# A change to a kernel

A Trainium2 kernel in raw Bass. Each change is traced through the code before it is run; then its result is given, and at the end why.

## The inputs

From the reference program:

~~~python
D_MODEL = 2048
BATCH = 1
SEQ = 512
DEPTH = 1
DEC_BATCH = 8
DEC_SEQ = 4
PAST_LEN = 2048
PAGE_SIZE = 128
D_MIX = D_MODEL
N_GROUPS = 4
D_GROUP = D_MIX // N_GROUPS
HEAD_DIM = 64
N_HEADS_FOX = D_GROUP // HEAD_DIM
N_HEADS_SB = D_GROUP // HEAD_DIM
POOL_WINDOWS = (2, 4, 8, 16)
POOL_MAX = max(POOL_WINDOWS)
POOL_CH = D_GROUP // len(POOL_WINDOWS)
CONV_W = 4
LRU_BLOCKS = 8
LRU_BLOCK_DIM = D_GROUP // LRU_BLOCKS
LRU_C = 8.0
D_FF = 4 * D_MODEL
D_IN = 9 * D_GROUP + N_HEADS_FOX
QBLOCK = 128
FORGET_BIAS = 2.0
EPS = 1e-6
kernel_name = 'hybrid_pool_rglru_fox_stickbreak_step'
~~~

The reference program's inputs, by name, type and shape:

~~~text
x_prompt: float32 [1, 512, 2048]
x_sample: float32 [8, 4, 2048]
cache_fox_kv: float32 [1, 160, 128, 2, 8, 64]
cache_fox_logf: float32 [1, 160, 128, 8]
cache_sb_kv: float32 [1, 160, 128, 2, 8, 64]
state_pool: float32 [1, 8, 15, 512]
state_conv: float32 [1, 8, 3, 512]
state_lru: float32 [1, 8, 512]
page_table: int32 [8, 16]
norm1_g: float32 [1, 2048]
w_in: float32 [1, 2048, 4616]
pool_w: float32 [1, 4, 128, 128]
pool_scale: float32 [1, 512]
conv_w: float32 [1, 4, 512]
conv_b: float32 [1, 512]
lru_wa: float32 [1, 8, 64, 64]
lru_ba: float32 [1, 512]
lru_wx: float32 [1, 8, 64, 64]
lru_bx: float32 [1, 512]
lru_lambda: float32 [1, 512]
fox_bf: float32 [1, 8]
fox_q_g: float32 [1, 64]
fox_k_g: float32 [1, 64]
out_g: float32 [1, 2048]
w_out: float32 [1, 2048, 2048]
norm2_g: float32 [1, 2048]
w_up: float32 [1, 2048, 8192]
w_down: float32 [1, 8192, 2048]
~~~

## The kernel

This version passes the check below. Parts that the changes do not touch are left out, as marked.

~~~python
from contextlib import ExitStack
import numpy as np
import concourse.bass as bass
from concourse import mybir
F32 = mybir.dt.float32
F32R = mybir.dt.float32r
I32 = mybir.dt.int32
ALU = mybir.AluOpType
ACT = mybir.ActivationFunctionType
AX_X = mybir.AxisListType.X
P = 128
D_MODEL, D_GROUP, D_FF = 2048, 512, 8192
SEQ, DEC_BATCH, DEC_SEQ = 512, 8, 4
NEW = DEC_BATCH * DEC_SEQ
TOK = SEQ + NEW
HALF = TOK // 2
# ... lines 17 to 19 left out
PAGE, PAST = 128, 2048
PAGES = PAST // PAGE
POOL_PAGES = 160
HEADS, HEAD_DIM = 8, 64
PAIRS = HEADS // 2
KEYS = PAST + NEW
KT = D_MODEL // P
# ... lines 27 to 37 left out
UP_UNITS, DOWN_UNITS, ROW_PAIRS = 32, 48, 8
UNITS_MLP = UP_UNITS + DOWN_UNITS
HID_SLOTS, RING, RAW = 7, 4, 6
# ... lines 41 to 47 left out
OPENS += [HID_TILES + _x for _x in OPENS[:ROW_PAIRS]]
def window(s):
    return OPENS[s], OPENS[s + ROW_PAIRS]
HID_LOADS = window(DOWN_UNITS - 1)[1]
FIRST_TILES = window(0)[1]
def user_of(i):
# ... lines 54 to 65 stand in the diff
        return D_MODEL // 256
    k0, k1 = window(v - UP_UNITS)
    return k1 - k0
U_POOL, X_LRU, G_LRU, FQ, FK, FV, SQ, SK, SV = range(9)
Y_POOL, Y_LRU, Y_SB, Y_FOX = U_POOL, X_LRU, SQ, FQ
V_SLOTS, X_SLOTS = 4, 6
# ... lines 72 to 78 left out
for _name, _n in _W:
    PARAM[_name] = _at
    _at += _n
# ... lines 82 to 85 left out
for _name, _n in _K:
    CONST[_name] = _at
    _at += _n
# ... lines 89 to 92 left out
for _name, _n in _D:
    DCONST[_name] = _at
    _at += _n
N_DCONST = _at
def build_step(nc, xT, w_forget, weights, w_early, params, consts, dconsts, pool_w, lru_w, state_pool,
# ... lines 98 to 101 left out
    BASE = 16512
    A_CONST = BASE
    A_RAW = A_CONST + 8192 + 4096 + 2176
    A_PROJ = A_RAW + 6 * CHUNK * 4
# ... lines 106 to 108 left out
    def at(name, shape, dt, offset):
        return nc.alloc_sbuf_tensor_at(name, shape, dt, offset=offset)
    class Region:
        def __init__(self, start, end):
            self.next, self.end = start, end
        def take(self, name, shape, dt=F32):
# ... lines 115 to 117 left out
            assert self.next <= self.end, (name, self.next, self.end)
# ... lines 119 to 129 left out
    r.end += 4096
# ... lines 131 to 215 left out
    HALF_K = KT // 2
    A_N2 = A_PROJ + 8 * SLOT
    A_RES = A_PROJ + 4 * SLOT
    A_LINES = A_N2 + 8192
    A_XOP0 = A_LINES + 3 * HALF * 4
    XOP = 2 * HALF_K * HALF * 4
    A_UP_RAW = A_XOP0 + 2 * XOP
    A_UP_SUM = A_UP_RAW + RAW * 4096
    A_RING = BASE + XOP
    A_XOP6 = A_RING + 3 * 8192
    A_XOP = [A_XOP0, A_XOP0 + XOP, A_PROJ, A_PROJ + XOP, BASE, A_RES, A_XOP6]
# ... lines 227 to 232 stand in the diff
    A_SLOT = [A_RING, A_RING + 8192, A_RING + 2 * 8192, A_N2]
    ring = [at(f"ring{i}", [P, 2, 1024], F32R, A_SLOT[i]) for i in range(RING)]
    lines = at("lines", [P, 3, HALF], F32, A_LINES)
    hid_out = at("hid_out", [P, 7, 2, HALF], F32R, A_HID)
    hid_h, hid_f = hid_out[:, :, 0], hid_out[:, :, 1].bitcast(F32)
    ends_b = at("ends_b", [P, 2, HALF], F32, A_HID + 14 * HALF * 4)
    ends_a = at("ends_a", [P, 2, HALF], F32, A_XOP6 + XOP)
    HID = 14 * HALF * 4
    hid_in = [at(f"hid_in{o}", [P, n, HID_SLOTS, 2, HALF], F32R, a)
              for o, n, a in ((P1, 2, A_XOP0), (P6, 2, A_PROJ), (P7, 1, BASE), (P4, 1, A_RES), (P3, 1, A_XOP6))]
    IN_AT = {P1: (0, 0), P2: (0, 1), P6: (1, 0), P5: (1, 1), P7: (2, 0), P4: (3, 0), P3: (4, 0)}
    DOWN_AT = [A_UP_RAW + 3072 * i for i in range(RAW)] + [A_RING + 3072 * i for i in (6, 7)]
    down_raw = [at(f"down_raw{i}", [P, 768], F32, DOWN_AT[x]) for i, x in enumerate((5, 0, 3, 4, 6, 7, 1, 2))]
    down_sum = [at(f"down_sum{i}", [P, 768], F32, A_UP_RAW + 3072 * (RAW + i)) for i in range(2)]
    down_ring = [at(f"down_ring{i}", [P, 2, 768], F32R, (A_RING + 6144 * i) if i < RING - 1 else A_N2) for i in range(RING)]
# ... lines 248 to 252 left out
    bank = ctx.enter_context(nc.psum_tensor("bank", [P, 8, 512], F32))
# ... lines 254 to 355 left out
    f_score, s_score = sem("f_score"), sem("s_score")
    f_max = sem("f_max")
    f_exp = sem("f_exp")
    f_prob, s_prob = sem("f_prob"), sem("s_prob")
# ... lines 360 to 363 left out
    f_av, s_av = sem("f_av"), sem("s_av")
# ... lines 365 to 379 left out
    d_ln = sem("d_ln")
# ... lines 381 to 385 left out
    d_weight = sem("d_weight")
# ... lines 387 to 400 left out
    class After:
        def __init__(self, s, left):
            self.s, self.left = s, left
        def at(self, n):
            return self.s, self.left + n
    xr_in = [After(s, n) for s, n in zip(wo_loaded + v_first, (16 * KT // 2, 16 * KT // 2, 64, 64))]
    part_in = [After(s, n) for s, n in ((small_in, 5 * 16), (table_in, 16), (signs_in, 16), (early_outs, 4 * 16))]
    raw_in = [After(s, n) for s, n in zip(x_loaded + k_loaded[:2] + w_piece_in[:2], 4 * [16] + 2 * [1024] + 2 * [16])]
# ... lines 409 to 417 stand in the diff
    hid_high, hid_ready = After(d_total, 8), After(d_max, 8)
    a_joined, b_joined = After(d_own, 16), After(d_prob, 16)
    n_outs = [0]
    class Own:
        def __init__(self, eng, s):
# ... lines 423 to 427 left out
        def wait(self, n=None):
# ... lines 429 to 438 left out
    def high_part(act, c0, i=0, step=0):
# ... lines 440 to 444 left out
        nc.scalar.activation(w_hi[c0 % 2][:], w_raw[c0 % 2][:], ACT.Copy).then_inc(w_high, 1)
# ... lines 446 to 453 left out
    def low_part(dve, c0, i=0, step=0):
        dve.wait_ge(w_high, c0 + 1 + step * i)
        nc.vector.tensor_tensor(w_lo[c0 % 2][:], w_raw[c0 % 2][:], w_hi[c0 % 2][:].bitcast(F32),
                                ALU.subtract).then_inc(w_low, 1)
    def products(base, hi, lo, row, begin, end):
        spans = [(0, 0, SPAN), (1, SPAN, SPAN), (2, 2 * SPAN, 2 * THIRD)]
        def high():
            for b, t, n in spans:
                ins = nc.tensor.matmul(bank[:, base + b, 0:n], hi, row[:, t:t + n], start=begin, stop=end)
# ... lines 463 to 467 left out
        if begin:
# ... lines 469 to 474 left out
    def y_products(base, hi, lo, row, begin, end):
        for w, part_, first in ((hi, 0, begin), (hi, 1, False), (lo, 0, False)):
            for h in range(2):
                t = TOK * part_ + HALF * h
                ins = nc.tensor.matmul(bank[:, base + h, 0:HALF], w, row[:, t:t + HALF], start=first,
                                       stop=(end and w is lo))
# ... lines 481 to 533 left out
    def copy_extra(act, out, n, done, rows=P):
# ... lines 535 to 537 left out
        nc.scalar.activation(out[:, :, EXTRA:], halves(bank[0:rows, b + 2, 0:2 * THIRD]), ACT.Copy).then_inc(extra, 1)
    def sum_tile(dve, out, n, per=0, i=0, rows=P):
        b = tile_of(n)
        dve.wait_ge(extra, n + 1 + per * i)
        nc.vector.tensor_tensor(out, out, bank[0:rows, b:b + 2, 0:HALF], ALU.add).then_inc(evac, 1)
    def gained_low(row, src, gain, s):
# ... lines 544 to 546 left out
        nc.vector.scalar_tensor_tensor(out=low_b(row), in0=x[:, :, EXTRA:], scalar=gain, in1=hi[:, :, EXTRA:],
                                       op0=ALU.mult, op1=ALU.subtract).then_inc(s, 1)
    def square_tile(act, src, t, tmp, k0, t0):
        if t >= t0 + 2:
            act.wait_ge(summed, k0 + t - 1)
        elif t0 > 0:
            act.wait_ge(y_low, k0 + t - 1)
        nc.scalar.activation(tmp[t % 2][:], src, ACT.Square).then_inc(squares, 1)
# ... lines 555 to 564 left out
    def group_norm_act(act, own):
        act.wait_ge(d_comb, 2 * DEC_BATCH)
        root(act, own, group_root(0)[:], J_Y, GT)
        for t in range(2 * GT):
# ... lines 569 to 572 left out
            nc.scalar.activation(y_row(t)[:, 0:TOK], n2_tmp[t % 2][:], ACT.Copy).then_inc(y_high, 1)
    def sum_square(dve, t, tmp, total, k0, t0):
        dve.wait_ge(squares, k0 + t + 1)
        if t == t0:
            nc.vector.tensor_copy(total[:], tmp[t % 2][:]).then_inc(summed, 1)
        else:
            dve.wait_ge(summed, k0 + t)
            nc.vector.tensor_tensor(total[:], total[:], tmp[t % 2][:], ALU.add).then_inc(summed, 1)
    def group_norm_dve(dve, early_copy):
        def low(t):
            dve.wait_ge(y_high, t + 1)
            row = y_row(t)
            nc.vector.tensor_tensor(row[:, TOK:], n2_tmp[t % 2][:], row[:, 0:TOK].bitcast(F32), ALU.subtract).then_inc(y_low, 1)
# ... lines 586 to 597 left out
    def sum_channels(pe, src, j):
        if j > J_Y + 1:
            pe.wait_ge(rstd, j)
        for h in range(2):
            ins = nc.tensor.matmul(sums_at(j)[:, h], ones, src[:, h * HALF:h * HALF + HALF], start=True, stop=True)
# ... lines 603 to 619 left out
    for _c in range(C_OUT):
        _g, _s = lru_step(_c)
        for _use, _on in ((("x", _g), _s == 1), (("pool", POOL_AT.get(_c)), _c in POOL_AT),
# ... lines 623 to 629 left out
    def piece_slot(v, block_):
        m = 4 * v + block_
        if v < UP_UNITS:
            return m % RAW, 16 * (m // RAW + 1)
        i = m % 8
        before = len(range(i, 4 * UP_UNITS, RAW)) if i < RAW else 0
        return i, 16 * (before + (v - UP_UNITS) // 2 + 1)
    def raw(v, block_):
        i, _ = piece_slot(v, block_)
        return (up_raw if v < UP_UNITS else down_raw)[i][:, 0:P * depth(v)]
    def sums(v, i):
# ... lines 641 to 653 stand in the diff
    def _(sp):
        pages = []
        def load_keys(u):
            b, x = divmod(u, 2)
            if x == 0:
# ... lines 659 to 680 left out
        for c in range(2, C_OUT):
# ... lines 682 to 702 left out
            if c == 24:
                sp.wait_ge(new_lf, 1)
                sp.wait_ge(lf_rows, 1)
                for b in range(DEC_BATCH):
                    r0 = ROWS * (b % 4) + ROWS - HEADS
                    k0 = 4 * PAGE + DEC_SEQ * b
                    sp.dma_start(decay[r0:r0 + HEADS, b // 4, k0:k0 + DEC_SEQ],
# ... lines 710 to 731 left out
        def store_part(i):
            if i in STORED:
                n = STORED.index(i)
# ... lines 735 to 759 left out
        for s in range(X_SLOTS):
            sp.wait_ge(xh_stored[s], 16 * ((STORED.index(LATE[0]) - 1 - s) // X_SLOTS + 1))
# ... lines 762 to 790 left out
        before = {0: (LAST_UP + 1, LAST_UP + 2), 1: (LAST_UP + 4,), 2: (LAST_UP,), 3: (LAST_UP + 1,),
                  6: (LAST_UP + 4, LAST_UP + 5), 7: (LAST_UP + 5, LAST_UP)}
        for v in range(UNITS_MLP):
            for b in (A11, A12, A21, A22) if v < UP_UNITS else (A21, A22, A11, A12) if v < UP_UNITS + 2 else (A11, A21, A12, A22):
# ... lines 795 to 801 left out
                elif v >= UP_UNITS:
                    sp.wait_ge(*product_done.at(AT[UP_UNITS - 1, P4] + 1))
                elif m >= RAW:
                    sp.wait_ge(*freed(m - RAW))
                if v < UP_UNITS:
                    src = w_up[v, b]
                else:
                    k0, k1 = window(v - UP_UNITS)
                    src = w_down[(v - UP_UNITS) % ROW_PAIRS, b][:, P * k0:P * k1]
                sp.dma_start(raw(v, b), src).then_inc(raw_in[i].s, 16)
# ... lines 812 to 818 left out
    def _(pool):
# ... lines 820 to 836 left out
        for g in range(GT):
# ... lines 838 to 867 left out
            nc.gpsimd.tensor_tensor(d[:], d[:], u, ALU.subtract).then_inc(pool_diff, 1)
# ... lines 869 to 918 left out
        def load_first(o):
            r, a = IN_AT[o]
            pool.wait_ge(*product_done.at(AT[LAST, o] + 1))
# ... lines 922 to 924 left out
        def load_part(i, r):
            last = REGIONS[r][-1]
            if i < HID_SLOTS:
                pool.wait_ge(*product_done.at(AT[LAST, last] + 1))
            else:
                pool.wait_ge(*product_done.at(AT[UP_UNITS + user_of(i - HID_SLOTS), last] + 1))
# ... lines 931 to 938 left out
        def add_rows(j):
            pool.wait_ge(res_stored[0], 16 * 7)
            pool.wait_ge(res_stored[1], 16)
            pool.wait_ge(*combined.at(2 * (UP_UNITS + j) + 2))
# ... lines 943 to 969 left out
    def _(act):
        own = Own(act, act_own)
        def f(out, in_, func, **kw):
            return nc.scalar.activation(out, in_, func, **kw)
        act.wait_ge(par_in, 16)
        act.sem_inc(w_high, 1)
        for q in range(4):
            act.wait_ge(piece_loaded(q), 16)
            f(w_hi[1][:, piece(q)], w_raw[1][:, piece(q)], ACT.Copy).then_inc(piece_high(q)[0], 1)
            act.wait_ge(x_loaded[q], 16)
            for t in range(4 * q, 4 * q + 4):
                f(high_of(x_act[:, t]), halves(x_in[:, t]), ACT.Copy, scale=pcol("norm1", t)).then_inc(a_high, 1)
        def gate_copy():
            act.wait_ge(gate_mm, 1)
            f(halves(gate_rows), spare, ACT.Copy).then_inc(gate_parts, 1)
# ... lines 985 to 1027 left out
        def pool_out(g):
            act.wait_ge(src_out, 32)
            act.wait_ge(spare_mm, SPARE["pool", g] + 1)
            f(halves(proj[:, Y_POOL, g]), spare, ACT.Copy, scale=pcol("pool_scale", g)).then_inc(spare_read, 1)
# ... lines 1032 to 1099 left out
        def v_store(n):
            act.wait_ge(v_turned, n + 1)
            x, tt = divmod(n, 5)
            if tt < 4:
                f(v_tok[x][:, tt], bank[:, turn_bank(n)], ACT.Copy).then_inc(v_stored, 1)
            else:
                act.wait_ge(c_ready, x + 1)
                f(v_new[x][0:NEW], bank[0:NEW, turn_bank(n)], ACT.Copy).then_inc(v_stored, 1)
# ... lines 1108 to 1111 left out
        f(c_prompt[0:HEADS], pc[0:HEADS], ACT.Copy).then_inc(v_stored, 1)
# ... lines 1113 to 1123 left out
        def prompt_exp(i):
            n = (i % 4 + 1) * P
            act.wait_ge(f_max, i + 1)
            if i >= 2:
                act.wait_ge(f_pt, i - 1)
            f(pf[i % 2][:, 0:n], bank[:, 0, 0:n], ACT.Exp, bias=stat[:, i % 2, 0:1],
              accum_out=stat[:, i % 2, 1:2]).then_inc(f_exp, 1)
        def prompt_turned(k):
            n = (k % 4 + 1) * P
            act.wait_ge(s_pt, k + 1)
            if k >= 1:
                act.wait_ge(s_av, k)
            f(pts[:, 0:n], bank[:, 2, 0:n], ACT.Copy).then_inc(s_ptsb, 1)
        def prompt_weights(i):
# ... lines 1138 to 1141 left out
            f(ps[i % 2][:, 0:n], pa[i % 2][:, 0:n], ACT.Exp).then_inc(s_prob, 1)
        def prompt_out(k):
            h, q = divmod(k, 4)
            o = HEAD_DIM * ((h + 1) % 2)
            act.wait_ge(s_av, k + 1)
# ... lines 1147 to 1166 left out
        def seq_turned(u):
# ... lines 1168 to 1172 left out
            own.then(f(pt_t[:], bank[:, 5].rearrange("p (j r) -> p j r", j=4), ACT.Copy))
            f(pt_new[0:NEW], bank[0:NEW, 6, 2 * P:3 * P], ACT.Copy).then_inc(d_ptsb, 1)
# ... lines 1175 to 1215 left out
        for i in range(UNITS - 1):
# ... lines 1217 to 1235 left out
            for n in {UNITS - 4: (0, 1), UNITS - 3: (2, 3), UNITS - 2: (4,)}.get(i, ()):
                early_square(n)
        last_units()
        end_stage(act, 1)
        group_norm_act(act, own)
        def op_high_part(n):
# ... lines 1242 to 1249 stand in the diff
            f(part_of(n, 0), factor(v, o), ACT.Copy).then_inc(op_high.s, 1)
        for t in range(KT):
            c = C_OUT + t // 2
            if t % 2 == 0 and c + 1 < C_MLP:
                high_part(act, c + 1)
            if t == KT - 2:
                act.wait_ge(w_low, C_MLP)
                act.wait_ge(strips, 4 * (C_MLP - 1))
                for n in range(RING - 1):
                    op_high_part(n)
            act.wait_ge(added, t + 1)
            square_tile(act, x_res[:, t], t, n2_tmp, K_2, 0)
        root(act, own, n2_tmp[3][:], J_2, KT)
# ... lines 1263 to 1296 stand in the diff
        def hidden_high(v):
            act.wait_ge(*hid_mixed.at(v + 1))
            f(hid_h, hid_f, ACT.Copy).then_inc(hid_high.s, 1)
        for n, (v, o) in enumerate(RUN):
            if o == P1:
                copy_line(v, n, ROOT_LINE)
            if o == P6:
                copy_line(v, n, MID_LINE)
            if o == P7:
                copy_line(v, n, TOP_LINE)
            if n + RING < len(RUN):
# ... lines 1308 to 1313 stand in the diff
                first_squares(v)
                second_squares(v)
            if o == P6 and 1 <= v <= UP_UNITS:
                hidden_high(v - 1)
    @block.vector
    def _(dve):
# ... lines 1320 to 1328 left out
        for q in range(4):
            dve.wait_ge(*piece_high(q))
            v.tensor_tensor(w_lo[1][:, piece(q)], w_raw[1][:, piece(q)], w_hi[1][:, piece(q)].bitcast(F32), ALU.subtract
# ... lines 1332 to 1335 left out
        def input_sums(first, end):
            for q in range(first, end):
# ... lines 1338 to 1340 left out
                v.tensor_tensor(x_sq[:, 0:4], x_sq[:, 0:4], x_sq[:, 4 * q:4 * q + 4], ALU.add).then_inc(x_folds, 1)
            for n in (2, 1) if end == 4 else ():
                dve.wait_ge(x_folds, 5 - n)
                v.tensor_tensor(x_sq[:, 0:n], x_sq[:, 0:n], x_sq[:, n:2 * n], ALU.add).then_inc(x_folds, 1)
# ... lines 1345 to 1349 left out
        def channel_vectors():
# ... lines 1351 to 1355 left out
            own.then(v.tensor_tensor(derived[:, 8:12], derived[:, 8:12], derived[:, 16:20], ALU.add))
# ... lines 1357 to 1360 left out
        def forget_sum():
            low = sq_tmp[0:HEADS]
            dve.wait_ge(scaled, 1)
            own.then(v.tensor_scalar(low, logit[:], par[0:HEADS, PARAM["fox_b"]:PARAM["fox_b"] + 1], 0.0,
                                     ALU.add, ALU.min))
            own.wait()
            dve.wait_ge(lf_ln, 1)
            v.tensor_tensor(logit[:], low, rs_tmp[0:HEADS], ALU.subtract).then_inc(new_lf, 1)
        def decay_sums():
            dve.wait_ge(lf_rows, 1)
            dve.wait_ge(decay_in, 16 * 8)
            for g in range(2):
                v.tensor_tensor_scan(decay[:, g], ones[:, 0:1].to_broadcast([P, 4 * PAGE + NEW]), decay[:, g], 0.0,
                                     ALU.mult, ALU.add).then_inc(decay_sum, 1)
        def decay_rows():
# ... lines 1376 to 1378 left out
            for g in range(2):
                v.tensor_scalar(decay[:, g], decay[:, g], dstat[:, 16 + g:17 + g], -1.0, ALU.add, ALU.mult
# ... lines 1381 to 1383 left out
        def convolve(g):
# ... lines 1385 to 1398 left out
            own.then(v.tensor_scalar(y, x[:, 0:SEQ], tap(PRE), pcol("conv_b", g), ALU.mult, ALU.add))
            own.then(v.tensor_scalar(ys, ext_conv[:, g, :, PRE:], tap(PRE), pcol("conv_b", g), ALU.mult, ALU.add))
            for back in range(1, CONV_W):
                own.wait()
                a = v.scalar_tensor_tensor(out=y[:, back:], in0=x[:, 0:SEQ - back], scalar=tap(PRE - back),
                                           in1=y[:, back:], op0=ALU.mult, op1=ALU.add)
# ... lines 1405 to 1412 left out
        def gate_bounds(g):
            for n, (name, e) in enumerate((("a", lr), ("x", li))):
                dve.wait_ge(spare_read, SPARE[name, g] + 1)
                v.tensor_scalar(e[:], e[:], 1e38, 1.0, ALU.min, ALU.add).then_inc(gates_in, 1)
# ... lines 1417 to 1537 left out
        def pad_queries(x):
            for h in range(2):
                o = HEAD_DIM * h
                for a in range(PAIRS):
                    src = proj[o:o + HEAD_DIM, (FQ, SQ)[x], a, SEQ:].rearrange("p (b t) -> p b t", b=DEC_BATCH)
                    r0 = 8 * a + DEC_SEQ * h
                    v.tensor_copy(q_pad[x][o:o + HEAD_DIM, :, a, r0:r0 + DEC_SEQ], src).then_inc(q_padded, 1)
# ... lines 1545 to 1547 left out
        v.tensor_tensor_scan(pc[0:HEADS], ones[0:HEADS, 0:1].to_broadcast([HEADS, SEQ]), logit[:, 0:SEQ], 0.0,
                             ALU.mult, ALU.subtract).then_inc(c_ready, 1)
# ... lines 1550 to 1552 left out
        v.tensor_tensor(c_prompt[HEAD_DIM:], pc[0:HEADS], c_prompt[0:HEADS].bitcast(F32), ALU.subtract).then_inc(c_ready, 1)
        dve.wait_ge(kv_stored, 16 * 3)
        def prompt_max(i):
            n = (i % 4 + 1) * P
            dve.wait_ge(f_score, i + 1)
            v.tensor_reduce(stat[:, i % 2, 0:1], bank[:, 0, 0:n], AX_X, ALU.max, negate=True).then_inc(f_max, 1)
        def prompt_turned(k):
            n = (k % 4 + 1) * P
            dve.wait_ge(f_pt, k + 1)
            if k >= 1:
                dve.wait_ge(f_av, k)
            v.tensor_copy(ptf[:, 0:n], bank[:, 2, 0:n]).then_inc(f_ptsb, 1)
        def prompt_out(k):
            h, q = divmod(k, 4)
            o = HEAD_DIM * (h % 2)
            dve.wait_ge(f_av, k + 1)
            v.tensor_copy(proj[o:o + HEAD_DIM, Y_FOX, h // 2, P * q:P * q + P], bank[o:o + HEAD_DIM, 3, 0:P]
                          ).then_inc(f_y, 1)
        def prompt_sums(i):
# ... lines 1572 to 1579 left out
            v.tensor_tensor(a, z, pc[:, 0:n], ALU.subtract).then_inc(s_diff, 1)
        def prompt_prob(i):
            n = (i % 4 + 1) * P
            dve.wait_ge(f_exp, i + 1)
            own.then(v.reciprocal(stat[:, i % 2, 2:3], stat[:, i % 2, 1:2]))
            own.wait()
            v.tensor_scalar(pf[i % 2][:, 0:n], pf[i % 2][:, 0:n], stat[:, i % 2, 2:3], None, ALU.mult
                            ).then_inc(f_prob, 1)
# ... lines 1588 to 1598 left out
        def seq_sums(u):
# ... lines 1600 to 1609 left out
            v.tensor_tensor(d_p[:, SEQ:], bank[:, 5, 0:NEW], d_r[:, SEQ:], ALU.subtract).then_inc(d_diff, 1)
# ... lines 1611 to 1641 left out
        def early_copy(i):
            t = EARLY_TILES[i // 2]
            if i in STORED:
                n = STORED.index(i)
# ... lines 1646 to 1652 left out
        def part_add(n):
# ... lines 1654 to 1658 left out
            v.tensor_tensor(s, s, y_tmp[:, 0:TOK - DEC_SEQ], ALU.add).then_inc(y_part_sum, 1)
        def new_add(g):
            dve.wait_ge(y_part_sq, 7 + g)
            v.tensor_reduce(y_total[:, g, TOK - DEC_SEQ:], y_new[:, g], AX_X, ALU.add).then_inc(y_part_sum, 1)
        def last_add(g):
            dve.wait_ge(y_part_sq, 9 + g)
            dve.wait_ge(y_part_sum, 6)
            v.tensor_tensor(y_total[:, g], y_total[:, g], n2_tmp[g][:], ALU.add).then_inc(y_part_sum, 1)
# ... lines 1667 to 1715 left out
        def add_to_x(t):
            dve.wait_ge(strips, 4 * (C_OUT + t // 2) + 2 * (t % 2) + 2)
            b = tile_of(T_OUT + t)
            v.tensor_tensor(halves(x_res[:, t]), halves(x_res[:, t]), bank[:, b:b + 2, 0:HALF], ALU.add).then_inc(added, 1)
        def norm_parts(t):
            sum_square(dve, t, n2_tmp, n2_tmp[2], K_2, 0)
        def join(t):
# ... lines 1723 to 1725 left out
            v.tensor_tensor(x_res[:, t], x_res[:, t], x_part[:, t], ALU.add).then_inc(x_joined, 1)
        def op_low_part(n):
            u, o = RUN[n]
            dve.wait_ge(*op_high.at(n + 1))
            v.tensor_tensor(part_of(n, 1), factor(u, o), part_of(n, 0).bitcast(F32), ALU.subtract).then_inc(op_low.s, 1)
        def raw_here(u, b):
# ... lines 1732 to 1744 stand in the diff
            v.tensor_tensor(sums(u, 1), sums(u, 0), raw(u, A11), ALU.subtract).then_inc(s2_made.s, 1)
        def sum_3(u):
            dve.wait_ge(*s1_made.at(u + 1))
            raw_here(u, A11)
            v.tensor_tensor(raw(u, A21), raw(u, A11), raw(u, A21), ALU.subtract).then_inc(s3_made.s, 1)
        def sum_4(u):
            dve.wait_ge(*op_low.at(AT[u, P6] + 1))
            raw_here(u, A12)
            dve.wait_ge(*s2_made.at(u + 1))
            v.tensor_tensor(sums(u, 1), raw(u, A12), sums(u, 1), ALU.subtract).then_inc(s4_made.s, 1)
        for t in range(KT):
            if t == 0:
                for i in LATE:
                    slot = STORED.index(i)
# ... lines 1759 to 1768 stand in the diff
            join(t)
            dve.wait_ge(x_joined, t + 1)
            add_to_x(t)
            if t >= 1:
                norm_parts(t - 1)
        norm_parts(KT - 1)
        dve.wait_ge(rstd, J_2 + 1)
        def normed_row(t):
            dve.wait_ge(*((res_stored[0], 16 * 7) if t < KT - 2 else (res_stored[1], 16)))
            v.scalar_tensor_tensor(out=x_res[:, t], in0=x_res[:, t], scalar=pcol("norm2", t), in1=n2_tmp[3][:],
# ... lines 1779 to 1805 stand in the diff
            s = u - UP_UNITS
            if 1 <= u < UP_UNITS:
                dve.wait_ge(*a_squared.at(u))
            elif s == ROW_PAIRS:
                dve.wait_ge(*a_squared.at(UP_UNITS))
# ... lines 1811 to 1814 left out
            out = rows[s][:, 0:4:3] if 0 <= s < ROW_PAIRS else ends_a[:]
            v.tensor_tensor(out, lines[:, ROOT_LINE:TOP_LINE + 1:2], banks(u, 0), ALU.add
                            ).then_inc(combined.s, 1)
        def second_ends(u):
            dve.wait_ge(*product_done.at(AT[u, P3] + 1))
# ... lines 1820 to 1828 left out
            out = rows[s][:, 1:3] if 0 <= s < ROW_PAIRS else ends_b[:]
            v.tensor_tensor(out, lines[:, MID_LINE:TOP_LINE + 1], banks(u, 1), ALU.add).then_inc(combined.s, 1)
        def mix_hidden(u):
            dve.wait_ge(*a_squared.at(u + 1))
            dve.wait_ge(*b_squared.at(2 * u + 2))
            v.tensor_tensor(hid_f[:, P5], ends_b[:, 0], hid_f[:, P1], ALU.subtract).then_inc(hid_first.s, 1)
            v.tensor_tensor(hid_f[:, P7], hid_f[:, P3], ends_b[:, 0], ALU.subtract).then_inc(hid_first.s, 1)
            dve.wait_ge(*hid_first.at(2 * u + 1))
            v.tensor_tensor(hid_f[:, P6], hid_f[:, P3], hid_f[:, P5], ALU.subtract).then_inc(hid_second.s, 1)
            dve.wait_ge(*hid_second.at(u + 1))
            v.tensor_tensor(hid_f[:, P4], hid_f[:, P2], hid_f[:, P6], ALU.subtract).then_inc(hid_mixed.s, 1)
        def hidden_low(u):
            dve.wait_ge(*hid_high.at(u + 1))
            v.tensor_tensor(hid_f, hid_f, hid_h.bitcast(F32), ALU.subtract).then_inc(hid_ready.s, 1)
        def join_a(u):
# ... lines 1844 to 1849 left out
            dve.wait_ge(*combined.at(2 * u + 1))
            v.tensor_tensor(rows[j][:, 0:4:3], rows[j][:, 0:4:3], ends_a[:], ALU.add).then_inc(a_joined.s, 1)
        def join_b(u):
# ... lines 1853 to 1858 left out
            dve.wait_ge(*combined.at(2 * u + 2))
            v.tensor_tensor(rows[j][:, 1:3], rows[j][:, 1:3], ends_b[:], ALU.add).then_inc(b_joined.s, 1)
        for n, (u, o) in enumerate(RUN):
            if o == P7:
                first_ends(u)
# ... lines 1864 to 1872 stand in the diff
                mix_hidden(u - 1)
            if o == P2 and u > UP_UNITS + ROW_PAIRS:
                join_b(u - 1)
            if o == P5 and 1 <= u <= UP_UNITS:
                hidden_low(u - 1)
            if o == P4 and u >= UP_UNITS + ROW_PAIRS:
                join_a(u)
            if u + 1 < UNITS_MLP and o in (P6, P5, P7):
                {P6: sum_1, P5: sum_2, P7: sum_3}[o](u + 1)
        join_b(UNITS_MLP - 1)
    @block.tensor
    def _(pe):
        mm = nc.tensor.matmul
        pe.sem_inc(strips, 4)
        def gate_products(q):
            pe.wait_ge(x_loaded[q], 16)
            for t in range(4):
                for h in range(2):
                    ins = mm(spare[ROWS * t:ROWS * t + ROWS, h], w_gate[:, 4 * q + t],
# ... lines 1892 to 1902 left out
        def gate_logits():
            pe.wait_ge(consts_in, 16)
            pe.wait_ge(gate_parts, 1)
            for h in range(2):
                ins = mm(spare[0:HEADS, h], cc("sum_rows", 0, HEADS), gate_rows[:, h * HALF:h * HALF + HALF], start=True,
# ... lines 1908 to 1913 left out
        def small_product(use, w, x):
# ... lines 1915 to 1922 left out
            for h in range(2):
                ins = mm(spare[:, h], w, x[:, h * HALF:h * HALF + HALF], start=True, stop=True)
# ... lines 1925 to 1943 left out
        for c in range(2, C_OUT):
# ... lines 1945 to 1956 left out
            def group_sums():
                p = EARLY_AT.index(c - 1)
                pe.wait_ge(y_sq, p + 1)
                pe.wait_ge(head_rs, c - HEAD_AT)
                for h in range(2):
                    ins = mm(spare[:, h], ones, y_sum[:, h * HALF:h * HALF + HALF], start=True, stop=True)
# ... lines 1963 to 1995 left out
        def scores(i):
# ... lines 1997 to 2000 left out
            if i >= 1:
                pe.wait_ge(f_exp, i)
# ... lines 2003 to 2013 left out
        def turn(k, x):
            pe.wait_ge((f_prob, s_prob)[x], k + 1)
# ... lines 2016 to 2019 left out
            src, n = (pf, ps)[x][k % 2], k % 4 + 1
# ... lines 2021 to 2023 left out
        def weigh(k):
# ... lines 2025 to 2031 left out
            for j in range(q + 1):
                for x in range(2):
# ... lines 2034 to 2037 left out
                    if j == q:
                        ins.then_inc((f_av, s_av)[x], 1)
# ... lines 2040 to 2072 left out
        def seq_shift(u):
            if u % 2 == 0:
                pe.wait_ge(d_top, u // 2 + 1)
                mm(bank[:, 4, 200:201], top[:], minus_one, start=True, stop=True).then_inc(d_shift, 1)
            else:
                pe.wait_ge(d_diff, u // 2 + 1)
                mm(bank[:, 4, 200:201], dc("after", 0, P), d_r[:, 0:1], start=True, stop=True).then_inc(d_shift, 1)
# ... lines 2080 to 2083 left out
        def seq_sum(u):
            pe.wait_ge(d_part, u // 2 + 1)
            mm(bank[:, 4, 202:203], dc("same_row", 0, P), dstat[:, 7:8], start=True, stop=True).then_inc(d_total, 1)
        def seq_weigh(u, pieces=range(4)):
            x = u % 2
            pe.wait_ge(d_ptsb, u + 1)
            for c in pieces:
# ... lines 2091 to 2096 left out
                for j in range(4):
                    ins = mm(bank[ROWS * j:ROWS * j + ROWS, 6], pt_t[:, c, ROWS * j:ROWS * j + ROWS], v_ring[:, (4 * u + c) % V_SLOTS, j],
                             start=(c == 0), stop=(c == 3))
                ins.then_inc(d_av, 1)
        def seq_combine(u):
            pe.wait_ge(d_own, u + 1)
            pe.wait_ge(d_scale, u + 1)
            for a in range(PAIRS):
                ins = mm(bank[:, 6, DEC_SEQ * a:DEC_SEQ * a + DEC_SEQ], o_own[:, P * a:P * a + P], dstat[:, 12:16],
                         start=True, stop=True)
            ins.then_inc(d_comb, 1)
        def early_product(i, part_):
# ... lines 2109 to 2116 left out
            for k in (2 * part_, 2 * part_ + 1):
                y = proj[:, EARLY[k // GT], k % GT, HALF * h:HALF * h + HALF]
                ins = mm(bank[:, early_bank(i), 0:HALF], wo[t % 2][:, k], y, start=(k == 0), stop=(k == 2 * GT - 1))
# ... lines 2120 to 2181 left out
        def mean_square():
            pe.wait_ge(summed, K_2 + KT)
            sum_channels(pe, n2_tmp[2], J_2)
        mean_square()
        BANK = {P1: X_BANK, P2: 0, P6: X_BANK, P5: 1, P7: X_BANK, P4: 2, P3: 1}
# ... lines 2187 to 2195 stand in the diff
            if o == P7:
# ... lines 2197 to 2204 stand in the diff
            def operand(k):
                if u < UP_UNITS:
                    return x_op[o][:, :, k]
                r, a = IN_AT[o]
                return hid_in[r][:, a, (k0 + k) % HID_SLOTS]
            for k in range(depth(u)):
                i = k0 + k
                if u == UP_UNITS and k == 0:
                    pe.wait_ge(first_in[o], 16)
                if u > UP_UNITS and o == P1 and i >= FIRST_TILES:
# ... lines 2215 to 2222 stand in the diff
            for k in range(depth(u)):
# ... lines 2224 to 2230 stand in the diff
    c = np.zeros((P, N_CONST), np.float32)
    def put(name, a):
        c[:, CONST[name]:CONST[name] + a.shape[1]] = a
    i, j = np.indices((P, P))
    put("ident", (i == j).astype(np.float32))
# ... lines 2236 to 2355 left out
~~~

## The check

Each version is built for the chip and then run in the instruction-level simulator with its race detector on. The run must end, and the outputs must be finite and agree with the reference within bounds. A version can fail by a data race, a semaphore race, a deadlock, NaN or inf, wrong values, a read of memory that it has not written, or a refusal by the build. The simulator fills memory that was never written with NaN and refuses most reads of bytes that still belong to an earlier tile.

## Change 1, to the kernel above

~~~diff
--- before.py
+++ after.py
@@ -54,12 +54,17 @@
     return max(s for s in range(DOWN_UNITS) if window(s)[0] <= i)
 A11, A12, A21, A22 = range(4)
 P1, P2, P6, P5, P7, P4, P3 = range(7)
-RUN = []
-for _v in range(UNITS_MLP):
-    RUN += [(_v, P1), (_v - 1, P3)] if _v not in (0, UP_UNITS) else [(_v - 1, P3)] * (_v > 0) + [(_v, P1)]
+PLAIN = Q11, Q12, Q21, Q22 = range(7, 11)
+X01 = 11
+PLAIN_TURNS = (Q11, Q12, Q21, Q22), (Q22, Q11, Q12, Q21)
+RUN = [(0, _o) for _o in PLAIN]
+for _v in range(1, UNITS_MLP):
+    RUN += [(_v, P1), (_v - 1, P3)] if _v not in (1, UP_UNITS) else [(_v - 1, P3)] * (_v > 1) + [(_v, P1)]
     RUN += [(_v, _o) for _o in (P2, P6, P5, P7, P4)]
 RUN.append((UNITS_MLP - 1, P3))
-X_HIGH_AT, X_LOW_AT = {0: P7, 1: P4, 2: P3}, {1: P7, 2: P4, 3: P3}
+X_ORDER = {_o: _n + 1 for _n, _o in enumerate((P1, P2, P3, X01, P5, P7, P6, P4))}
+X_LOW_ORDER = {_o: _n + 1 for _n, _o in enumerate((P1, P2, P3, X01, P5, P6, P4, P7))}
+X_MIX_AT, X_HIGH_AT, X_LOW_AT = 3, {3: P6, 4: P4}, {4: P6, 5: P4, 6: P7}
 AT = {_x: _n for _n, _x in enumerate(RUN)}
 def depth(v):
     if v < UP_UNITS:
@@ -227,6 +232,7 @@
     A_HID = A_RES + XOP
     assert A_UP_SUM + 2 * 4096 <= A_END
     x_op = [at(f"x_op{o}", [P, 2, HALF_K, HALF], F32R, A_XOP[o]) for o in range(7)]
+    x_01 = at("x_01", [P, 2, HALF_K, HALF], F32R, A_XOP[P6])
     x_dif = {o: at(f"x_dif{o}", [P, HALF_K, HALF], F32, A_XOP[o] + XOP // 2) for o in (P6, P5, P7, P4)}
     up_raw = [at(f"up_raw{i}", [P, 1024], F32, A_UP_RAW + 4096 * i) for i in range(RAW)]
     up_sum = [at(f"up_sum{i}", [P, 1024], F32, A_UP_SUM + 4096 * i) for i in range(2)]
@@ -409,9 +415,9 @@
     hid_loaded = [After(s, n) for s, n in zip(v_loaded + k_loaded[2:] + [lf_gather], (1024, 1024, 960, 960, 1024, 1024, 144))]
     x_normed, x_mixed, product_done = After(d_shift, 16), After(d_weight, 16), After(d_pt, 16)
     x_op_high, x_op_low = After(f_score, 32), After(s_score, 32)
-    s1_made, s2_made, s3_made, s4_made = (After(s, 32) for s in (f_max, f_exp, f_prob, s_prob))
+    s1_made, s2_made, s3_made, s4_made = (After(s, 31) for s in (f_max, f_exp, f_prob, s_prob))
     op_high, op_low = After(f_pt, 32), After(s_pt, 32)
-    line_copied, combined = After(f_av, 32), After(s_av, 32)
+    line_copied, combined = After(f_av, 29), After(s_av, 30)
     a_relu, a_squared = After(s_ln, 32), After(s_diff, 32)
     b_relu, b_squared = After(d_ln, 8), After(d_diff, 8)
     hid_first, hid_second, hid_mixed = (After(s, 8) for s in (d_stat, d_top, d_part))
@@ -641,13 +647,17 @@
         return (up_sum if v < UP_UNITS else down_sum)[i][:, 0:P * depth(v)]
     def factor(v, o):
         return {P1: raw(v, A11), P2: raw(v, A12), P6: sums(v, 1), P5: sums(v, 0), P7: raw(v, A21), P4: raw(v, A22),
-                P3: sums(v, 1)}[o]
+                P3: sums(v, 1)}[o] if o not in PLAIN else raw(v, PLAIN.index(o))
     def part_of(n, i):
         u = RUN[n][0]
-        return (ring if u < UP_UNITS else down_ring)[n % RING][:, i, 0:P * depth(u)]
+        return (ring if u < UP_UNITS else down_ring)[(n if u == 0 else n - 1) % RING][:, i, 0:P * depth(u)]
     def freed(m):
         v, b = divmod(m, 4)
-        return {A11: s3_made.at(v + 1) if v else op_low.at(1), A12: s4_made.at(v + 1), A21: op_low.at(AT.get((v, P7), 0) + 1),
+        if v == 0:
+            return op_low.at(AT[0, PLAIN[b]] + 1)
+        if (v, b) == (1, A11):
+            return op_low.at(AT[1, P1] + 1)
+        return {A11: s3_made.at(v + 1), A12: s4_made.at(v + 1), A21: op_low.at(AT.get((v, P7), 0) + 1),
                 A22: op_low.at(AT.get((v, P4), 0) + 1)}[b]
     block = ctx.enter_context(nc.Block())
     @block.sync
@@ -1242,8 +1252,8 @@
             v, o = RUN[n]
             if n >= RING:
                 act.wait_ge(*product_done.at(n - RING + 1))
-            if o in (P1, P2, P4):
-                i, count = piece_slot(v, {P1: A11, P2: A12, P4: A22}[o])
+            if o in (P1, P2, P4) or o in PLAIN:
+                i, count = piece_slot(v, {P1: A11, P2: A12, P4: A22, Q11: A11, Q12: A12, Q21: A21, Q22: A22}[o])
                 act.wait_ge(*raw_in[i].at(count))
             else:
                 act.wait_ge(*{P6: s2_made, P5: s1_made, P7: s3_made, P3: s4_made}[o].at(v + 1))
@@ -1263,34 +1273,38 @@
         def op_source(o):
             if o in x_dif:
                 return x_dif[o][:]
-            k0, h = {P1: (0, 0), P2: (HALF_K, 0), P3: (HALF_K, 1)}[o]
+            k0, h = {P1: (0, 0), P2: (HALF_K, 0), X01: (0, 1), P3: (HALF_K, 1)}[o]
             return x_res[:, k0:k0 + HALF_K, HALF * h:HALF * h + HALF]
-        X_READY = {P1: x_normed.at(8), P2: x_normed.at(KT), P6: x_mixed.at(2), P5: x_mixed.at(1), P7: x_mixed.at(3),
+        X_READY = {P1: x_normed.at(8), P2: x_normed.at(KT), X01: x_normed.at(KT), P6: x_mixed.at(3), P5: x_mixed.at(1), P7: x_mixed.at(2),
                    P4: x_mixed.at(4), P3: x_normed.at(KT)}
         def x_high(o):
             act.wait_ge(*X_READY[o])
-            f(x_op[o][:, 0], op_source(o), ACT.Copy).then_inc(x_op_high.s, 1)
+            f((x_01 if o == X01 else x_op[o])[:, 0], op_source(o), ACT.Copy).then_inc(x_op_high.s, 1)
         x_high(P1)
         x_high(P2)
         op_high_part(RING - 1)
-        x_high(P6)
-        x_high(P5)
+        for o in (P3, X01, P5, P7):
+            x_high(o)
         def copy_line(v, n, line):
             act.wait_ge(*product_done.at(n + 1))
-            if v:
+            if v >= 2:
                 act.wait_ge(*combined.at(2 * v - (1 if line == ROOT_LINE else 0)))
             f(lines[:, line], bank[:, 4 * (v % 2) + X_BANK, 0:HALF], ACT.Copy).then_inc(line_copied.s, 1)
         def first_relu(v):
-            act.wait_ge(*combined.at(2 * v + 1))
-            f(ends_a[:], ends_a[:], ACT.Relu).then_inc(a_relu.s, 1)
+            if v == 0:
+                act.wait_ge(*product_done.at(len(PLAIN)))
+            else:
+                act.wait_ge(*combined.at(2 * v + 1))
+            f(ends_a[:], bank[:, 0:2, 0:HALF] if v == 0 else ends_a[:], ACT.Relu).then_inc(a_relu.s, 1)
         def first_squares(v):
             act.wait_ge(*a_relu.at(v + 1))
             if v:
                 act.wait_ge(hid_stored, 16 * v)
             f(hid_f[:, 0:7:6], ends_a[:], ACT.Square).then_inc(a_squared.s, 1)
         def second_squares(v):
-            act.wait_ge(*combined.at(2 * v + 2))
-            f(ends_b[:], ends_b[:], ACT.Relu).then_inc(b_relu.s, 1)
+            if v:
+                act.wait_ge(*combined.at(2 * v + 2))
+            f(ends_b[:], bank[:, 2:4, 0:HALF] if v == 0 else ends_b[:], ACT.Relu).then_inc(b_relu.s, 1)
             act.wait_ge(*b_relu.at(v + 1))
             f(hid_f[:, P2], ends_b[:, 1], ACT.Square).then_inc(b_squared.s, 1)
             f(ends_b[:, 0], ends_b[:, 0], ACT.Square).then_inc(b_squared.s, 1)
@@ -1308,6 +1322,10 @@
                 op_high_part(n + RING)
             if n in X_HIGH_AT:
                 x_high(X_HIGH_AT[n])
+            if o == Q22:
+                first_relu(v)
+                first_squares(v)
+                second_squares(v)
             if o == P4 and v < UP_UNITS:
                 first_relu(v)
             if o == P3 and v < UP_UNITS:
@@ -1732,13 +1750,13 @@
             i, count = piece_slot(u, b)
             dve.wait_ge(*raw_in[i].at(count))
         def sum_1(u):
-            if u:
+            if u >= 2:
                 dve.wait_ge(*op_low.at(AT[u - 1, P5] + 1))
             raw_here(u, A21)
             raw_here(u, A22)
             v.tensor_tensor(sums(u, 0), raw(u, A21), raw(u, A22), ALU.add).then_inc(s1_made.s, 1)
         def sum_2(u):
-            if u:
+            if u >= 2:
                 dve.wait_ge(*op_low.at(AT[u - 1, P3] + 1))
             raw_here(u, A11)
             dve.wait_ge(*s1_made.at(u + 1))
@@ -1759,10 +1777,6 @@
                     dve.wait_ge(xh_stored[slot % X_SLOTS], 16 * (slot // X_SLOTS + 1))
             if t % 2 == 0 and t < KT - 2:
                 low_part(dve, C_OUT + t // 2 + 1)
-            if t == KT - 3:
-                sum_1(0)
-                sum_2(0)
-                sum_3(0)
             if t == KT - 2:
                 for m in range(RING - 1):
                     op_low_part(m)
@@ -1779,27 +1793,27 @@
                                    op0=ALU.mult, op1=ALU.mult).then_inc(x_normed.s, 1)
         def quarter(i, h):
             return x_res[:, HALF_K * i:HALF_K * i + HALF_K, HALF * h:HALF * h + HALF]
-        def mixed(o, a, b):
-            v.tensor_tensor(x_dif[o][:], a, b, ALU.subtract).then_inc(x_mixed.s, 1)
+        def mixed(o, a, b, op=ALU.subtract):
+            v.tensor_tensor(x_dif[o][:], a, b, op).then_inc(x_mixed.s, 1)
         def x_low(o, src):
-            dve.wait_ge(*x_op_high.at(o + 1))
-            v.tensor_tensor(x_op[o][:, 1], src, x_op[o][:, 0].bitcast(F32), ALU.subtract).then_inc(x_op_low.s, 1)
+            dve.wait_ge(*x_op_high.at(X_ORDER[o]))
+            op = x_01 if o == X01 else x_op[o]
+            v.tensor_tensor(op[:, 1], src, op[:, 0].bitcast(F32), ALU.subtract).then_inc(x_op_low.s, 1)
         for t in range(HALF_K + 3):
             normed_row(t)
         x_low(P1, quarter(0, 0))
         for t in range(HALF_K + 3, KT):
             normed_row(t)
         dve.wait_ge(*x_normed.at(KT))
-        mixed(P5, quarter(0, 1), quarter(0, 0))
         x_low(P2, quarter(1, 0))
         op_low_part(RING - 1)
-        dve.wait_ge(*x_mixed.at(1))
-        mixed(P6, quarter(1, 1), x_dif[P5][:])
+        x_low(P3, quarter(1, 1))
+        x_low(X01, quarter(0, 1))
+        mixed(P5, quarter(0, 1), quarter(0, 0))
         mixed(P7, quarter(1, 1), quarter(0, 1))
-        dve.wait_ge(*x_mixed.at(3))
-        dve.wait_ge(*x_op_low.at(1))
-        mixed(P4, quarter(1, 0), x_dif[P6][:])
-        x_low(P6, x_dif[P6][:])
+        sum_1(1)
+        sum_2(1)
+        sum_3(1)
         x_low(P5, x_dif[P5][:])
         def first_ends(u):
             dve.wait_ge(*line_copied.at(3 * u + 3))
@@ -1864,9 +1878,16 @@
             if o == P3:
                 second_ends(u)
             if n in X_LOW_AT:
-                x_low(X_LOW_AT[n], x_dif[X_LOW_AT[n]][:] if X_LOW_AT[n] in x_dif else quarter(1, 1))
+                x_low(X_LOW_AT[n], x_dif[X_LOW_AT[n]][:])
             if n + RING < len(RUN):
                 op_low_part(n + RING)
+            if n == X_MIX_AT:
+                dve.wait_ge(*product_done.at(len(PLAIN)))
+                dve.wait_ge(*x_mixed.at(2))
+                mixed(P6, x_dif[P7][:], quarter(0, 0), ALU.add)
+                dve.wait_ge(*x_mixed.at(3))
+                dve.wait_ge(*x_op_low.at(X_LOW_ORDER[X01]))
+                mixed(P4, quarter(1, 0), x_dif[P6][:])
             if o == P1:
                 sum_4(u)
             if o == P2 and 1 <= u <= UP_UNITS:
@@ -2187,9 +2208,11 @@
         def product(n):
             u, o = RUN[n]
             pe.wait_ge(*op_high.at(n + 1))
-            if o == P1 and u >= 2:
+            if u == 2 and o in (P1, P2):
+                pe.wait_ge(*(b_relu if o == P1 else a_relu).at(1))
+            if o == P1 and u >= 3:
                 pe.wait_ge(*line_copied.at(3 * (u - 1)))
-            if o in (P2, P5, P4) and u >= 2:
+            if o in (P2, P5, P4) and u >= 3:
                 pe.wait_ge(*combined.at(2 * (u - 1)))
             if o == P6:
                 pe.wait_ge(*line_copied.at(3 * u + 1))
@@ -2197,8 +2220,8 @@
                 pe.wait_ge(*line_copied.at(3 * u + 2))
             if o == P3:
                 pe.wait_ge(*combined.at(2 * u + 1))
-            if u == 0:
-                pe.wait_ge(*x_op_high.at(o + 1))
+            if u == 1:
+                pe.wait_ge(*x_op_high.at(X_ORDER[o]))
             k0 = window(u - UP_UNITS)[0] if u >= UP_UNITS else 0
             out = bank[:, 4 * (u % 2) + BANK[o], 0:HALF]
             first, last = o in (P1, P2, P5, P4), depth(u) - 1
@@ -2215,8 +2238,8 @@
                     pe.wait_ge(*hid_loaded[i % HID_SLOTS].at(80 * ((i + HID_SLOTS - FIRST_TILES) // HID_SLOTS)))
                 cols = slice(P * k, P * k + P)
                 mm(out, part_of(n, 0)[:, cols], operand(k)[:, 0], start=(first and k == 0), stop=False, skip_group_check=True)
-            if u == 0:
-                pe.wait_ge(*x_op_low.at(o + 1))
+            if u == 1:
+                pe.wait_ge(*x_op_low.at(X_LOW_ORDER[o]))
             for k in range(depth(u)):
                 mm(out, part_of(n, 0)[:, P * k:P * k + P], operand(k)[:, 1], start=False, stop=False, skip_group_check=True)
             pe.wait_ge(*op_low.at(n + 1))
@@ -2224,7 +2247,30 @@
                 ins = mm(out, part_of(n, 1)[:, P * k:P * k + P], operand(k)[:, 0], start=False, stop=(k == last),
                          skip_group_check=True)
             ins.then_inc(product_done.s, 1)
-        for n in range(len(RUN)):
+        def plain_product(h, o, begin, end):
+            n = b = PLAIN.index(o)
+            x = ((P1, P2), (X01, P3))[h][b % 2]
+            operand = x_01 if x == X01 else x_op[x]
+            out = bank[:, ((0, 3), (2, 1))[h][b // 2], 0:HALF]
+            pe.wait_ge(*op_high.at(n + 1))
+            pe.wait_ge(*x_op_high.at(X_ORDER[x]))
+            for k in range(HALF_K):
+                mm(out, part_of(n, 0)[:, P * k:P * k + P], operand[:, 0, k], start=(begin and k == 0), stop=False,
+                   skip_group_check=True)
+            pe.wait_ge(*op_low.at(n + 1))
+            for k in range(HALF_K):
+                mm(out, part_of(n, 1)[:, P * k:P * k + P], operand[:, 0, k], start=False, stop=False, skip_group_check=True)
+            pe.wait_ge(*x_op_low.at(X_LOW_ORDER[x]))
+            for k in range(HALF_K):
+                ins = mm(out, part_of(n, 0)[:, P * k:P * k + P], operand[:, 1, k], start=False,
+                         stop=(end and k == HALF_K - 1), skip_group_check=True)
+            if h == 1:
+                ins.then_inc(product_done.s, 1)
+        for o in PLAIN_TURNS[0]:
+            plain_product(0, o, o in (Q11, Q21), o in (Q12, Q22))
+        for o in PLAIN_TURNS[1]:
+            plain_product(1, o, o in (Q22, Q11), o in (Q12, Q21))
+        for n in range(len(PLAIN), len(RUN)):
             product(n)
     ctx.close()
 def constants():
~~~

### Trace

1. The hunks, in order.
   - `RUN`: unit 0 becomes four plain products Q11, Q12, Q21, Q22; new order tables for the x operands.
   - `x_01`: a new operand at `A_XOP[P6]`.
   - Semaphore bases: s1..s4 go from 32 to 31, `line_copied` to 29, `combined` to 30.
   - `factor`, `part_of` and `freed`: plain factors, ring slot `n-1` for u > 0, and new releases for unit 0 and (1, A11).
   - ACT: `op_high_part` waits, the order of `x_high`, `copy_line` from v >= 2, and unit 0's relus straight from banks 0:2 and 2:4.
   - DVE: `sum_1..3(0)` dropped and `(1)` added; the mixes of P6 and P4 move to loop step 3; `x_low` is reordered.
   - PE: guards for u = 1, 2, 3, and `plain_product` into banks 0, 3, 2, 1.

2. RUN. n = 0..3 are the Q products. (1,P1)..(1,P4) are n = 4..9, (2,P1) = 10, (1,P3) = 11, (2,P2) = 12. For 2 <= v < 32, (v,P1) = 7v-4, where it was 7v-1. With slot `n-1` this is 7v-5, the old index less 4, so ring slots and the switch to `down_ring` keep their places.

3. Ring reuse at the start. Is slot 3 free for n = 4? It waits `product_done.at(1)`. Only h = 1 increments, in the order Q22, Q11, Q12, Q21, so the first count is Q22, which held slot 3. n = 5 (slot 0) waits 2 = Q11, n = 6 (slot 1) waits 3 = Q12, n = 7 (slot 2) waits 4 = Q21. n = 8 (slot 3) waits 5 = product 4. All match.

4. Bases. `sum_k` runs from u = 1, so after unit 1 the real count is 33, and 31+u+1 = 33. `line_copied`: the first copy of unit 1 is 33, and 29+3+1 = 33. `combined`: `first_ends(1)` is 33, and 30+2+1 = 33. `a_relu`, `a_squared`, `b_relu` and `b_squared` still run for v = 0 and keep their bases. Counts agree.

5. Raw slots. m = 6 and 7 (unit 1 A21, A22) reuse slots 0 and 1 after `op_low` 1 and 2. Those two lows run at t = KT-2, before `sum_1(1)` waits for the pieces, so there is no cycle. m = 10 frees (1,A11) on `op_low` 5. `sum_2(1)` and `sum_3(1)` also read it, but they precede `op_low_part(4)` on the VectorE queue, which the Trainium skill gives as strict FIFO. Closed.

6. Arithmetic. Bank 0 takes A11·B11 + A12·B21, bank 3 takes A21·B11 + A22·B21, bank 2 takes A11·B12 + A12·B22, bank 1 takes A22·B22 + A21·B12. `start` is set for the first of each bank only. Banks 0:2 square into P1 and P3 (C11, C22). Banks 2:4 give `ends_b[0]` = C12 and `ends_b[1]` = C21, and P2 takes C21. The new P6 is B22-B12+B11, equal to the old one. The values hold.

7. x orders. Highs are issued P1, P2, P3, X01, P5, P7, then P6 at n = 3 and P4 at n = 4. Lows are P1, P2, P3, X01, P5, then P6, P4, P7 at n = 4, 5, 6. Both tables match. `mixed(P6)` overwrites the low half of `x_01` only after `product_done.at(4)`, when PE has finished with it. DVE at n = 0 needs `op_high` 5, which needs Q22's product, which needs lows 3 and 4, already issued; no deadlock.

8. PE on banks 0..3 for unit 2: n = 10 (bank `X_BANK`) waits `b_relu` 1, n = 12 (bank 0) waits `a_relu` 1, and banks 1 and 2 follow in program order. Unit 1 works in banks 4..7. Closed.

9. Which bytes do ACT's unit 0 results overwrite? XOP = 2·8·272·4 = 17408. `A_HID = A_RES + XOP`, and `ends_b` is at A_HID + 14·272·4 = A_RES + 32640. The line placing `x_res` is left out. Its start is inferred: the old `mixed(P4)` waits for `x_mixed.at(3)` and `x_op_low.at(1)`, which its operands do not need but its target A_RES + 8704 does if `x_res[4:8]` lies there. The four slots from A_RES up to A_N2 are also exactly 16·544·4 = 34816 bytes. With `x_res` at A_RES, row 15 begins at 15·2176 = 32640. So `ends_b[:, 0]` is row 15, tokens 0..271, part of `quarter(1, 0)`, and `ends_b[:, 1]` is part of `quarter(1, 1)`. Each `hid_f` tile lies in the second half of a row, within `quarter(1, 1)`.

10. Are the `hid_f` writes ordered? `first_squares(0)` writes rows 8 and 14 of `quarter(1,1)`. Its DVE readers are `x_low(P3)` and `mixed(P7)`. ACT has passed `x_high(P6)`, which waits `x_mixed.at(3)`, and both readers precede that count on DVE. The ACT readers are covered through DVE: `x_low(P3)` waits for the count of `x_high(P3)` before `x_mixed` 3. Closed for these.

11. Is the `ends_b` write ordered? ACT at n = 3 runs `op_high_part(7)` (waits `product_done` 4 and `s1_made.at(2)`), then `x_high(P6)` (waits `x_mixed.at(3)`), then `first_relu(0)` (waits `product_done`), `first_squares(0)` (waits its own `a_relu`), and `second_squares(0)`. The last now has its `combined` wait under `if v:`, so it writes `ends_b[:]` with no further wait. DVE at n = 3 does `mixed(P6, ...)`, which is `x_mixed` 3, and then `mixed(P4, quarter(1, 0), x_dif[P6][:])`, which is `x_mixed` 4 and reads row 15, tokens 0..271. ACT knows only count 3. Count 4 is first awaited by `x_high(P4)` at n = 4, after the relu. DVE does not wait for ACT's relu before this read either. No path orders the read and the write.

12. Did the old code order it? There DVE's own `second_ends(0)` wrote `ends_b`, and ACT's relu waited on `combined`, both behind `mixed(P4)` on the DVE queue. The change removes that chain. By duration, the relu would often land after the mix: x_high(P6) covers 2176 elements and two more ACT operations follow. Values may therefore be right, but duration is not ordering.

13. Weighing. Ring slots, counts, banks and products close. The one open pair is ACT's `ends_b` relu of unit 0 against DVE's `mixed(P4)` read of `quarter(1,0)` row 15. It rests on the inferred `x_res` address, which two separate facts support. The forecast is that the race detector reports this write against this read, with no earlier failure expected.

Verdict before the run: it fails with a data race (chance of passing: 23 in 100).

### Result

The version failed with a data race.

~~~text
RaceCondition: Single-core race (core 0)
WRITE(ends_b_172) without proper synchronization with prior op READ(x_res_141) which is DVE instruction #903, but this WRITE is only synchronized with DVE instructions through #902.
Prior Instruction I-11485 : DVE TensorTensor wait:S[s_score]>=36 out=[dt.float32@x_dif5_157_set:[[2176, 128], [1, 2176]]] in=[dt.float32@x_res_141_set+4352:[[8704, 128], [544, 8], [1, 272]], dt.float32@x_dif2_154_set:[[2176, 128], [1, 2176]]] op=AluOpType.subtract  update:S[d_weight]++1
Current Instruction I-6916 : ACT Activation out=[dt.float32@ends_b_172_set:[[544, 128], [1, 544]]] in=[dt.float32@bank_set+1024:[[4096, 128], [512, 2], [1, 272]], 0, 1, 0] func=ActivationFunctionType.Relu  update:S[d_ln]++1
~~~

## Trying a fix

Step 11 found this pair: I-11485, DVE #903, is `mixed(P4)`, reading `x_res` from element 4352, the start of row 8; I-6916 is the unit 0 Relu into `ends_b`. ACT knows #902, count 3. The Relu must await `x_mixed.at(4)`; waiting in `second_squares` delays nothing earlier.

~~~diff
--- before.py
+++ after.py
@@ -1303,6 +1303,5 @@
             f(hid_f[:, 0:7:6], ends_a[:], ACT.Square).then_inc(a_squared.s, 1)
         def second_squares(v):
-            if v:
-                act.wait_ge(*combined.at(2 * v + 2))
+            act.wait_ge(*(combined.at(2 * v + 2) if v else x_mixed.at(4)))
             f(ends_b[:], bank[:, 2:4, 0:HALF] if v == 0 else ends_b[:], ACT.Relu).then_inc(b_relu.s, 1)
             act.wait_ge(*b_relu.at(v + 1))
~~~

Count 4 of `x_mixed` is the increment of `mixed(P4)` itself, so its read of row 15 precedes the Relu. VectorE reaches it after `op_low_part(7)`, whose high part ScalarE issues earlier at n = 3, and the mix needs nothing from `second_squares`: no cycle. No count or space changes. Unit 0's earlier writes to `ends_a` and `hid_f` were passed by step 10 or rest on left-out layout, so a hidden second race remains the main risk. Chance of passing: 82 in 100.

The patched version passed the check.

The pass confirms that count 4 closes the reported pair, and the check found no second race; the patched version was not run on a chip. It is a cure: the Relu now follows the read's own increment. It holds that Relu, and what ScalarE has queued behind it, until `mixed(P4)` is done; the rest of the change stands. Making the same wait ahead of `first_relu(0)` would also serve, but would hold back two more operations.

## Why change 1 failed

A write over an operand must be ordered after every earlier read of those bytes, for instance through that read's own count or through the count of a later compute instruction of the reading engine; a count from an earlier instruction of the reading engine does not cover it. The Trainium skill's big-picture page gives the ground: engines run in parallel unless a semaphore orders them.

Before the change, `second_ends(0)` wrote `ends_b` from VectorE itself, behind the read, and the Relu waited for `combined`. At v = 0 the new `if v:` dropped that wait.

A chip could compute wrong values if the Relu lands first: `mixed(P4)` would then read unit 0's results in place of part of `quarter(1, 0)`.

The trace in hindsight. The forecast was right, by the true cause. Step 11 decided it, and the message names the same pair.

Step 7 is false in "which needs lows 3 and 4": Q22's h = 1 product uses P3, low 3, and the h = 0 products before it use lows 1 and 2; X01's low 4 is first needed by Q11. The no-deadlock finding stands.

Step 9 is false in saying that the old `mixed(P4)` does not need `x_mixed.at(3)` for its operands: `x_dif[P6]` was count 2 there, and this wait is what covers it. Only the excess of count 3 over count 2, and `x_op_low.at(1)`, point to the target.

Step 9 also rested on left-out lines: the place of `x_res`, and the value of SLOT behind "exactly 16·544·4 = 34816 bytes". The result settles that `ends_b` overlaps the part of `x_res` read there; it does not show SLOT. The pass of the patched version supports the closures of ring slots, counts and banks.

To carry over. When a change moves the write of a buffer to another engine, or drops a wait ahead of it, check which orderings the old queue and waits gave. Then, for every read of bytes that share the buffer's address, check that some path of waits still orders the write after that read.
